# A change to a kernel

A Trainium2 kernel in Tile. Each change is traced through the code before it is run; then its result is given, and at the end why.

## The inputs

From the reference program:

~~~python
D_MODEL = 1024
BATCH = 1
SEQ = 512
DEPTH = 1
N_MIXERS = 2
N_META = 16
FOX_HEADS = 16
FOX_HEAD_DIM = D_MODEL // FOX_HEADS
FOX_Q_BLOCK = 128
HGRN_EXPAND = 128
HGRN_HEADS = D_MODEL // HGRN_EXPAND
HGRN_DK = HGRN_EXPAND
HGRN_DV = D_MODEL // HGRN_HEADS
HGRN_CHUNK = 64
FFN_HIDDEN = -(-8 * D_MODEL // (3 * 256)) * 256
N_FOX = (DEPTH + N_MIXERS - 1) // N_MIXERS
N_HGRN = DEPTH // N_MIXERS
EPS = 1e-6
CHUNK = 64
D_CONV = D_MODEL
CONV_K = 31
SSM_EXPAND = 2
D_INNER = SSM_EXPAND * D_MODEL
SSM_HEADDIM = 64
SSM_HEADS = D_INNER // SSM_HEADDIM
SSM_GROUPS = 4
SSM_HPG = SSM_HEADS // SSM_GROUPS
SSM_STATE = 128
SSM_CONV_K = 4
N_BRANCHES = 2
IN_GLU = 2 * D_CONV
IN_Z = D_INNER
IN_XBC = D_INNER + 2 * SSM_GROUPS * SSM_STATE
IN_DT = SSM_HEADS
IN_GATE = N_BRANCHES * D_MODEL
D_IN_PROJ = IN_GLU + IN_Z + IN_XBC + IN_DT + IN_GATE
MOE_GROUPS = 8
MOE_EXPERTS_PER_GROUP = 8
N_EXPERTS = MOE_GROUPS * MOE_EXPERTS_PER_GROUP
MOE_TOP_K = 2
D_FF_EXPERT = D_MODEL // 2
def setup_inputs(seed=0):
    out = dict(first_inputs(seed))
    for name, value in second_inputs(seed + 1).items():
        if name != "x":
            out[name + "_2"] = value
    return out
def setup_inputs(seed=0):
    import zlib
    import numpy as np
    out = dict(_drawn_inputs(seed))
    spreads = {}
    factors = {'attn_norm': 6.557,
     'ffn_norm': 3.544,
     'fox_q_norm': 8.0,
     'fox_k_norm': 8.0,
     'b_ada_2': 2.958,
     'norm1_g_2': 7.913,
     'cv_dw_b_2': 8.0,
     'cv_ln_g_2': 8.0,
     'cv_ln_b_2': 8.0,
     'ssm_conv_b_2': 8.0,
     'd_skip_2': 168.803,
     'ssm_norm_g_2': 8.0,
     'norm2_g_2': 6.317,
     'b_grp_2': 8.0,
     'b_er_2': 8.0,
     'final_g_2': 23.86}
    for name, (base, spread) in spreads.items():
        noise = np.random.default_rng([zlib.crc32(name.encode()), seed]).standard_normal(out[name].shape)
        drawn = base * np.exp(spread * noise) if base else spread * noise
        out[name] = jnp.asarray(drawn.astype(out[name].dtype))
    for name, factor in factors.items():
        out[name] = (out[name] * factor).astype(out[name].dtype)
    return out
~~~

## The kernel

This version passes the check below. Parts that the changes do not touch are left out, as marked.

~~~python
import itertools
from contextlib import ExitStack
import concourse.bass as bass
import concourse.tile as tile
from concourse import mybir
from concourse._compat import with_exitstack
F32 = mybir.dt.float32
F32R = mybir.dt.float32r
I32 = mybir.dt.int32
U32 = mybir.dt.uint32
AF = mybir.ActivationFunctionType
OP = mybir.AluOpType
# ... lines 13 to 23 left out
class Stream:
    def __init__(self, K, raw, parts, look):
        self.K, self.raw_n, self.parts_n, self.look = K, raw, parts, look
# ... lines 27 to 71 left out
    def fill(self, splits=9):
        i = self.n_get
        while self.n_dma < min(i + self.raw_n, len(self.src)):
            self._dma(self.n_dma)
            self.n_dma += 1
        while self.n_split < min(i + self.look + 1, len(self.src), splits + self.n_get):
            list(self._steps(self.n_split, 1))
            self.n_split += 1
    def get(self, fill=True):
# ... lines 81 to 84 left out
        self.raw.pop(i - 1, None)
        h, l = self.parts.pop(i)
        return h, l, self.raw[i]
class Kern:
# ... lines 89 to 92 left out
        self.ps = p("ps", space=PSUM)
# ... lines 94 to 102 left out
    def bank(self, tag, shape=(128, 512), bufs=None):
        n = {"A": 4, "B": 2, "C": 1, "E": 1}[tag]
        return self.ps.tile(list(shape), F32, name="ps" + tag, tag=tag, bufs=n)
# ... lines 106 to 142 left out
    def flush(self):
        while self.pend:
# ... lines 145 to 159 left out
    def form_b(self, x, nk, nfb, evac, raw_hook=None, halves=False):
# ... lines 161 to 164 left out
        for fb, ts_ in parts:
            acc = {t: self.bank("A") for t in ts_}
# ... lines 167 to 179 left out
    def form_a(self, x, nk, n256, evac, n_last=None):
        xh, xl = x
        for fb in range(n256):
            acc = [self.bank("A") for _ in range(2)]
# ... lines 184 to 252 left out
    def consts(self):
# ... lines 254 to 259 left out
        nc.gpsimd.affine_select(self.ident, self.ones[:, 0:128], pattern=[[-1, 128]], compare_op=OP.is_equal,
                                fill=0.0, base=0, channel_multiplier=1)
# ... lines 262 to 268 left out
        nc.gpsimd.affine_select(m, self.ones[:, 0:128], pattern=[[-1, 128]], compare_op=OP.is_ge,
                                fill=0.0, base=0, channel_multiplier=1)
        nc.vector.tensor_scalar(self.maskr, m, 1.0, -NEG, op0=OP.subtract, op1=OP.mult)
        nc.gpsimd.affine_select(self.tri, self.ones, pattern=[[1, 512]], compare_op=OP.is_ge,
                                fill=0.0, base=0, channel_multiplier=-1)
FILLS = [(s[0], int(s[1])) for s in "v0 g0 v1 g1 v2 g2 g3 v3 g4 g5 g6 g7".split()]
COUNTS = "214421131401113131122243120021003000"
def first_block(K, a, mod):
# ... lines 277 to 305 left out
    b = K.bank("B", (128, KD))
# ... lines 307 to 341 left out
    def meta_norm():
# ... lines 343 to 347 left out
        def fin():
            b = K.bank("B", (128, KD, NM))
# ... lines 350 to 373 left out
    def qk_evac(fb, t, acc):
# ... lines 375 to 378 left out
        def fin():
            qn = got[0]
            b = K.bank("B", (128, 4, 128))
# ... lines 382 to 390 left out
    def raw_hook(fb, kb, raw):
# ... lines 392 to 400 left out
        if kb == 3:
            s4 = K.t2([128, 512])
            nc.scalar.copy(s4, pm)
            def fin():
                b = K.bank("B", (NM, 512))
                nc.tensor.matmul(b, K.gsum, s4, start=True, stop=True)
                kn = qk_norm(b, NM)()
                def fin2():
                    b2 = K.bank("B", (128, 4, NM))
# ... lines 410 to 429 left out
    def logits(w):
        lf = K.t4([16, L])
        pf = K.narrow((w[:, 0:4], w[:, 4:8]), x, 16, K.t2)
        pfm = K.bank("B", (NM, NM))
# ... lines 434 to 447 left out
    def csum1(lf, lft):
        b = K.bank("B", (128, NT + 1, 16))
# ... lines 450 to 454 left out
    def csum2(lft, cT):
# ... lines 456 to 459 left out
        bm = K.bank("B", (16, NM))
# ... lines 461 to 467 left out
    def csum3(cT):
        b = K.bank("B", (128, NT, 16))
# ... lines 470 to 483 left out
    def value(q):
        ms = slice(q * 256, (q + 1) * 256)
        ws = []
        pm = K.bank("B", (128, 256))
# ... lines 488 to 494 left out
        for t in range(NT):
# ... lines 496 to 498 left out
            for kb, (h, l, _) in enumerate(ws):
# ... lines 500 to 505 left out
                if t == 0 and kb:
                    b = K.bank("B", (NM, 256))
# ... lines 508 to 544 left out
    def scores(u):
# ... lines 546 to 548 left out
        sc = [K.bank("A") for _ in range(2)]
        off = 0 if big else NM
        ka, kl = kp[m], kb[m % 2]
        qa = qp.pop(u)
# ... lines 553 to 568 left out
    def soft(u):
        m, i = units[u]
        w = 128 * (i + 1)
        sc = st.pop(u)
# ... lines 573 to 597 left out
    def norm(u):
        m, i = units[u]
        w = 128 * (i + 1)
        P, rs, rm = st.pop(u)
# ... lines 602 to 607 left out
    def ptrans(u):
        m, i = units[u]
        P = st.pop(u)
# ... lines 611 to 613 left out
        for g in range(0, len(blks), 4):
# ... lines 615 to 617 left out
            b = K.bank("B", (128, 4, 128))
# ... lines 619 to 631 left out
    def pv(u):
        m, i = units[u]
        pt, ptm = st.pop(u)
# ... lines 635 to 653 left out
    def put_o():
        m = whole.pop(0)
# ... lines 656 to 660 left out
    def need(*f):
        while len(fills) > sum(nf[FILLS.index(f) + 1:]):
            next(fills.pop(0))
# ... lines 664 to 674 left out
    while K.pend:
        if len(fills) > sum(nf[1:]):
            next(fills.pop(0))
        K.tick()
    for u in range(nu + 4):
# ... lines 680 to 694 left out
        for _ in range(min(int(COUNTS[u]), len(fills))):
            next(fills.pop(0))
# ... lines 697 to 701 left out
    while whole:
        put_o()
    while fills:
        next(fills.pop(0))
# ... lines 706 to 710 left out
    K.form_b(K.X, KD, 2, norm_evac(K, gain), halves=True)
    K.flush()
def norm_evac(K, gain):
# ... lines 714 to 716 left out
    def evac(fb, t, acc):
# ... lines 718 to 727 left out
        if fb == 1 and t % 2:
            rr = K.tiny([128, 2])
            def scale():
# ... lines 731 to 734 left out
                two.extend((n[t - 1 + e], K.diag(rr[:, e:e + 1]), t - 1 + e) for e in range(2))
# ... lines 736 to 745 left out
def ffn(K, a, mix):
# ... lines 747 to 749 left out
    for half, n in ((0, 6), (1, 5)):
        g = {}
        def evac(m, acc):
# ... lines 753 to 757 left out
            else:
                j = 2 * q + e - 2
                y = K.t2([128, S])
                nc.vector.tensor_tensor(y, g.pop(j), acc, op=OP.mult)
                K.split(hh[:, j], hl[:, j], y)
        if half == 0 and mix:
            mods, credit = mod_steps(K, a), [0.0]
            def tick():
                credit[0] += MOD_RATE
                while credit[0] >= 1:
# ... lines 768 to 787 left out
    K.scb = K.con.tile([128, KD], F32, name="scb")
    K.mod = K.dr.tile([6 * D], F32, name="mod")
# ... lines 790 to 797 left out
        nc.vector.tensor_scalar(K.scb, th, 0.5, None, op0=OP.mult)
    K.later(20, fin)
def mod_steps(K, a):
# ... lines 801 to 823 left out
    for r in range(3):
        acc = [K.tp.tile([128, D], F32, name="row", tag="row", bufs=K.nrow) for _ in range(2)]
        for k in range(KD):
            for i in range(2):
                load()
                c, w = K.scb[:, k:k + 1], raws.pop(0)
# ... lines 830 to 834 left out
        K.later(3, lambda r=r, acc=acc: sums(r, acc))
# ... lines 836 to 838 left out
def mixer_consts(K, a):
# ... lines 840 to 851 left out
    K.cols = c.tile([128, 64], F32, name="cols")
    K.cw31 = c.tile([128, 8, 31], F32, name="cw31")
    K.cw4 = c.tile([128, 24, 4], F32, name="cw4")
    n2 = K.const.tile([128, 24], F32, name="n2c")
    K.A2, K.B2 = n2[:, 0:8], n2[:, 8:16]
    def turn():
        b = K.bank("B", (128, 64))
        nc.tensor.transpose(b, st, K.ident[0:64, 0:64])
        nc.scalar.copy(K.cols, b)
        b = K.bank("B", (128, 4, 6))
# ... lines 862 to 866 left out
        b = K.bank("B", (128, 8, 43))
# ... lines 868 to 873 left out
    K.dsk = c.tile([128, 16], F32, name="dsk")
# ... lines 875 to 877 left out
    K.dtb = c.tile([32, 1], F32, name="dtb")
    nc.gpsimd.dma_start(K.dtb, a["dt_bias_2"][0].rearrange("(p o) -> p o", o=1))
    K.alog = c.tile([128, 32], F32, name="alog")
    nc.gpsimd.dma_start(K.alog, a["a_log_2"][0].rearrange("(o n) -> o n", o=1).to_broadcast([128, 32]))
def mixer_in(K, a):
# ... lines 883 to 893 left out
    B1.append(K.big.tile([4, 4, 128], F32R, name="four"))
# ... lines 895 to 897 left out
    def part(fb, t, acc):
# ... lines 899 to 913 left out
        def scale():
# ... lines 915 to 924 left out
            two.extend((qa[t - 1 + e], K.diag(p[:, e:e + 1]), t - 1 + e) for e in range(2))
# ... lines 926 to 944 left out
def mixer(K, a):
# ... lines 946 to 958 left out
    def tick_bg():
        for i in range(2):
            credit[i] += rate[i]
            while credit[i] >= 1:
                credit[i] -= 1
                if bg[i] and next(bg[i][0], 0) == 0:
                    bg[i].pop(0)
    K.on_tick = tick_bg
# ... lines 967 to 999 left out
    def dt1():
        b = K.bank("B", (128, NT, 32))
# ... lines 1002 to 1006 left out
    def dt2():
        b = K.bank("B", (128, NT, 32))
        mm(b, K.tri[:, 0:128], ad, start=True, stop=True)
        s_.activation(nacs, b, AF.Copy, scale=-1.0)
        b = K.bank("B", (128, NT, 32))
# ... lines 1012 to 1051 left out
    def evac_u(q, e, acc):
# ... lines 1053 to 1060 left out
        v_.scalar_tensor_tensor(pad[:, 30:], th, 1.0, hold.pop(m), op0=OP.add, op1=OP.mult)
# ... lines 1062 to 1097 left out
    def ssd(g):
        d = gr[g]
        while not all(i in d for i in range(6)):
# ... lines 1101 to 1113 left out
        b = K.bank("B", (128, 4, 128))
# ... lines 1115 to 1118 left out
        b = K.bank("B", (128, 3, 128))
# ... lines 1120 to 1126 left out
        def xtr(c):
            b = K.bank("B", (128, 8, 64))
# ... lines 1129 to 1151 left out
        def seg(m):
            for e in range(2):
                r = 2 * m + e
                b = K.bank("B", (128, 4, 128))
# ... lines 1156 to 1169 left out
        def out(m):
# ... lines 1171 to 1175 left out
            Wt.pop(2 * m), Wt.pop(2 * m + 1)
# ... lines 1177 to 1179 left out
            E = Eb.pop(m)
# ... lines 1181 to 1208 left out
        while ("z", 0) not in d:
# ... lines 1210 to 1215 left out
        while ("z", 1) not in d:
# ... lines 1217 to 1221 left out
        while ("z", 2) not in d:
# ... lines 1223 to 1225 left out
        while ("z", 3) not in d:
# ... lines 1227 to 1269 left out
        def f():
            also()
            next(gen, None)
        K.on_tick = f
# ... lines 1274 to 1276 left out
    def tick_ssd():
        tick_bg()
        if not cur and ready:
            cur.append(ready.pop(0))
        credit[2] += rate[2]
        while credit[2] >= 1:
            credit[2] -= 1
            if cur and next(cur[0], 0) == 0:
                cur.pop()
    def finish(g):
        while isinstance(gr[g], dict):
            K.tick()
    K.on_tick = tick_ssd
# ... lines 1290 to 1294 left out
    def ln():
        while bg[0] or bg[1]:
# ... lines 1297 to 1333 left out
        while gr:
# ... lines 1335 to 1341 left out
    for kind, g in MIX:
# ... lines 1343 to 1353 left out
        else:
            finish(g)
            K.form_a(lists(gr.pop(g)), 4, 4, evac_w(g))
# ... lines 1357 to 1361 left out
    while bg[0] or bg[1]:
# ... lines 1363 to 1365 left out
    K.on_tick = None
# ... lines 1367 to 1372 left out
    K.form_a((K.Cols([u[0] for u in uu]), K.Cols([u[1] for u in uu])), KD, 4, evac_cv)
# ... lines 1374 to 1377 left out
NOV = 32
UNITS = (2, 4, 2, 4, 2, 4, 2, 4, 2, 4, 2, 4, 2, 4, 2, 4, 4, 4, 4, 4)
NU = len(UNITS)
# ... lines 1381 to 1385 left out
def small(K, shape, dt=F32):
    return K.rk.tile(list(shape), dt, name="sm", tag="sm", bufs=18)
def interleaved(x, n):
    return x.rearrange("p (h c k) -> p h k c", h=2, k=n)
def moe_consts(K, a):
# ... lines 1391 to 1398 left out
    K.cb = P("cb", (128, 72))
    p_.dma_start(K.cb[:, 0:8], a["b_grp_2"][0].rearrange("(o n) -> o n", o=1).to_broadcast([128, 8]))
    p_.dma_start(K.cb[:, 8:72], a["b_er_2"][0].rearrange("(o n) -> o n", o=1).to_broadcast([128, 64]))
    K.G2 = P("G2", (128, D))
    p_.dma_start(K.G2, K.mod[5 * D:6 * D].rearrange("(o n) -> o n", o=1).to_broadcast([128, D]))
    K.iof = P("iof", (128, 128))
    p_.iota(K.iof, pattern=[[1, 128]], base=0, channel_multiplier=0, allow_small_or_imprecise_dtypes=True)
    K.ioc = P("ioc", (128, 1))
    p_.iota(K.ioc, pattern=[[0, 1]], base=0, channel_multiplier=1, allow_small_or_imprecise_dtypes=True)
    K.trs = P("trs", (128, 128), F32R)
    p_.tensor_tensor(K.trs, K.tri[:, 0:128], K.ident, op=OP.subtract)
    K.onr = P("onr", (128, 128), F32R)
# ... lines 1411 to 1418 left out
        v_.tensor_tensor(K.cb, K.cb, b, op=OP.add)
# ... lines 1420 to 1422 left out
    K.wr = wr
    K.lg = P("lg", (128, NT, 72))
    K.tot = P("tot", (128, NT, NE), F32R)
    nt = lambda name: P(name, (128, NT))
    K.gm, K.m1, K.m2 = [P(name, (128, NT, 8)) for name in ("gm", "m1", "m2")]
    K.el = P("el", (128, NT, 8))
    K.wt = [nt("wt0"), nt("wt1")]
    K.o0 = rk.tile([128, NT, 128], F32, name="o0", tag="o0", bufs=1)
    K.Z = rk.tile([128, KD, S], F32, name="z")
    K.gb = []
    K.keys, K.okeys, K.places = [P(name, (128, NT, 2)) for name in ("keys", "okeys", "places")]
    K.key, K.okey, K.place = [[x[:, :, n] for n in range(2)] for x in (K.keys, K.okeys, K.places)]
    K.eid = P("eid", (128, NT, 2))
    K.rks = P("rks", (128, NT, 2))
    K.comb = P("comb", (NE, 1))
    K.offc = P("offc", (NE, 1))
    p_.tensor_scalar(K.offc, K.ioc[0:NE], FIRST, AHEAD, op0=OP.is_lt, op1=OP.mult)
    p_.tensor_tensor(K.offc, K.offc, K.ioc[0:NE], op=OP.subtract)
def mix_out(K, a):
# ... lines 1442 to 1448 left out
    def turn(t, fb):
        b = K.bank("B", (128, 4, 128))
# ... lines 1451 to 1515 left out
    K.form_b(K.X, KD, 2, evac, lambda *_: K.R and K.R.fill(ahead.pop(0)), halves=True)
# ... lines 1517 to 1574 left out
def ranks(K):
# ... lines 1576 to 1585 left out
    for n in (2, 4):
        us = [u for u in range(NU) if UNITS[u] == n]
        while us:
            d = us[1] - us[0] if len(us) > 1 else 1
            m = 1
            while m < len(us) and us[m] - us[m - 1] == d:
                m += 1
            nc.gpsimd.iota(first[:, RANK[us[0]]:RANK[us[0]] + m * n].rearrange("p (m n) -> p m n", n=n),
                           pattern=[[128 * d, m], [128 // n, n]], base=128 * us[0] + 4096 * (n == 2),
# ... lines 1595 to 1606 left out
    v_.tensor_reduce(K.comb, first, axis=AX.X, op=OP.add)
# ... lines 1608 to 1611 left out
    K.lst = K.cb[:, 0:NE].bitcast(I32)
    v_.tensor_copy(K.lst, b[:, 0])
# ... lines 1614 to 1629 left out
def first_gather(K, ts):
    mm = K.nc.tensor.matmul
    for k in range(KD):
        new = k == 4 * len(K.gb)
        if new:
            K.gb.append(K.bank("A", (128, 4, 128)))
# ... lines 1636 to 1640 left out
def places(K, o, rel, ts, tile=None):
# ... lines 1642 to 1658 left out
    v_.tensor_tensor(ex, K.el, bc(K.m1), op=OP.subtract)
# ... lines 1660 to 1671 left out
    v_.tensor_tensor(K.wt[0], es, dn, op=OP.mult)
    v_.tensor_tensor(K.wt[1], x2, dn, op=OP.mult)
class Ring:
    def __init__(self, K, a):
        self.K, self.a = K, a
        self.order = [(u, w, h, i) for u, n in enumerate(UNITS) for w in ("w1_2", "w3_2", "w2_2") for h in range(2)
                      for i in range(n)]
        self.reg = {}
        self.slots = []
# ... lines 1681 to 1687 left out
        pool, bufs = self.slots[n % len(self.slots)]
        return pool.tile(shape, F32, name="we", tag="we", bufs=bufs)
    def matrix(self, u, w, i):
# ... lines 1691 to 1693 left out
        if (u, i) not in self.reg:
            r = RANK[u] + i
            self.reg[u, i] = self.K.nc.sync.value_load(self.K.lst[0:1, r:r + 1], min_val=0, max_val=NE - 1)
        return a[0, bass.ds(self.reg[u, i], 1)].rearrange("o r f -> (o r) f")
    def fill(self, now=99):
        end = min(self.n + now, len(self.order))
        while self.n < end and self.n < self.used + len(self.slots):
# ... lines 1701 to 1708 left out
            if u < NU - 1 or w != "w2_2" or h == 0:
# ... lines 1710 to 1719 left out
    def get(self, u, w, h):
        return [self.t.pop((u, w, h, i)) for i in range(UNITS[u])]
# ... lines 1722 to 1724 left out
def moe(K, a, out, mp):
# ... lines 1726 to 1728 left out
    K.tp = mp
    K.n2 = 3
    iof, ioc, wt, key, okey, place, tot = K.iof, K.ioc, K.wt, K.key, K.okey, K.place, K.tot
    A2, B2, G2 = K.A2, K.B2, K.G2
    T = lambda name, shape, dt=F32, n=1: mp.tile(list(shape), dt, name=name, tag=name, bufs=n)
    R = K.R
    def relative(keys, base):
        rel = []
        for n in range(2):
            r = small(K, (128, NT))
            if isinstance(base, float):
                v_.tensor_scalar(r, keys[n], -base, None, op0=OP.add)
            else:
                v_.tensor_scalar(r, keys[n], base, None, op0=OP.subtract)
            rel.append(r)
        return rel
    owb = lambda shape: T("owb", shape, F32, 2)
    def weighted(rel):
        ow = T("ow", (128, NT, 128))
        io = iof
        for t in range(NT):
            b = owb((128, 128))
            v_.tensor_scalar(ow[:, t], io, rel[0][:, t:t + 1], wt[0][:, t:t + 1], op0=OP.is_equal, op1=OP.mult)
            v_.tensor_scalar(b, io, rel[1][:, t:t + 1], wt[1][:, t:t + 1], op0=OP.is_equal, op1=OP.mult)
            p_.tensor_tensor(ow[:, t], ow[:, t], b, op=OP.add)
        return ow
    def chosen(rel):
        o = K.rk.tile([128, NT, 128], F32, name="o0", tag="o0", bufs=1)
        places(K, o, rel, range(NT), owb)
        return o
    def gather(x, o, k):
        b = K.bank("B", (128, 128))
        for t in range(NT):
            mm(b, K.Z[:, k, t * 128:(t + 1) * 128], o[:, t], start=t == 0, stop=t == NT - 1)
        into(x, b, k)
    def into(x, b, k, act=False):
        if act or k % 2:
            s_.activation(x[:, k], b, AF.Identity, scale=A2[:, k:k + 1], bias=B2[:, k:k + 1])
        else:
            v_.tensor_scalar(x[:, k], b, A2[:, k:k + 1], B2[:, k:k + 1], op0=OP.mult, op1=OP.add)
    def slots_T(ow):
        b = K.bank("B", (128, NT, 128))
        for t in range(NT):
            nc.tensor.transpose(b[:, t], ow[:, t], K.ident)
        oT = T("oT", (128, NT, 128), F32R, 2)
        w = T("wsl", (128, 1), F32, 4)
        v_.tensor_scalar(oT, b, 0.0, None, op0=OP.is_gt)
        v_.tensor_reduce(w, b.rearrange("p t n -> p (t n)"), axis=AX.X, op=OP.add)
        return oT, w
    def gated(b1, b3):
        g = K.t2([128, FE])
        s_.activation(g, b1, AF.Silu)
        v_.tensor_tensor(g, g, b3, op=OP.mult)
        return g
    def turn(g, hT):
        b = K.bank("B", (128, 4, 128))
        for i in range(4):
            nc.tensor.transpose(b[:, i], interleaved(g, 2)[:, i // 2, i % 2], K.ident)
        s_.copy(hT, b)
        return hT
    def weighed(b, wsl, f):
        y = K.t2([128, 512])
        v_.scalar_tensor_tensor(y, b, wsl, G2[:, f * 512:(f + 1) * 512], op0=OP.mult, op1=OP.mult)
        return y
    def scaled(b, wsl, f):
        y = weighed(b, wsl, f)
        yh, yl = T("yh", (128, 512), F32R, 2), T("yl", (128, 512), F32R, 2)
        K.split(yh, yl, y)
        return yh, yl
    def add_back(oT, y, t, f, bank=None):
        b = K.bank(bank or "CE"[f])
        for j in range(len(y)):
            mm(b, oT[:, t], y[j], start=j == 0, stop=j == len(y) - 1)
        r = res[:, t, f * 512:(f + 1) * 512]
        v_.tensor_tensor(r, r, b, op=OP.add)
    def unit(u, x, sl, back, fills, early):
        ne = UNITS[u]
        rows = [slice(128 // ne * e, 128 // ne * (e + 1)) for e in range(ne)]
        def step(q, n):
            for _ in range(n):
                if q:
                    q.pop(0)()
        hs = []
        for name in ("w1_2", "w3_2"):
            b = K.bank("A")
            for h in range(2):
                w = R.get(u, name, h)
                for k in range(4):
                    for e, r in enumerate(rows):
                        mm(b[r], x[:, 4 * h + k, r], w[e][:, k], start=h == 0 and k == 0,
                           stop=h == 1 and k == 3)
                R.done(u)
                for f in back[0:1] and back.pop(0):
# ... lines 1822 to 1827 stand in the diff
        step(fills, 1)
        bs = [K.bank("A") for _ in range(2)]
        def third(w, h, f):
            for k in range(2):
                for e, r in enumerate(rows):
                    mm(bs[f][r], hT[:, 2 * h + k, r], w[e][:, k, f * 512:(f + 1) * 512],
                       start=h == 0 and k == 0, stop=h == 1 and k == 1)
        if u == NU - 1:
            w = R.get(u, "w2_2", 0)
            for f in range(2):
                third(w, 0, f)
            step(fills, len(fills))
            oT, wsl = sl[0]
            fin = final()
            next(fin)
            w = R.get(u, "w2_2", 1)
            third(w, 1, 0)
            y = scaled(bs[0], wsl, 0)
            fin.send(lambda t: add_back(oT, y, t, 0, "CEBB"[t]))
            third(w, 1, 1)
            y1 = weighed(bs[1], wsl, 1)
            fin.send(lambda t: add_back(oT, y, t, 0, "CEBB"[t]))
            fin.send(lambda t: add_back(oT.bitcast(F32), (y1,), t, 1, "CEBB"[t]))
            return
        for h in range(2):
            w = R.get(u, "w2_2", h)
            for f in range(2):
                third(w, h, f)
            R.done(u)
            if h == 0:
                step(fills, 1)
        oT, wsl = sl[0]
        step(fills, len(fills))
        ys = [scaled(bs[f], wsl, f) for f in range(2)]
        return [[lambda t=t, f=f: add_back(oT, ys[f], t, f) for f in range(2)] for t in range(NT)]
    def overflow_list():
        b = K.bank("C", (128, NE))
        for t in range(NT):
            mm(b, K.onr, tot[:, t], start=t == 0, stop=t == NT - 1)
        cr = K.lg[:, 1, 0:NE]
        s_.copy(cr, b)
        yield
        b = K.bank("C", (NE, 128))
        nc.tensor.transpose(b, cr, K.ident)
        nov = K.tiny([NE, 1])
        cc, cap = K.tiny([NE, 1]), K.tiny([NE, 1])
        v_.tensor_scalar(cap, K.comb, 4096.0, None, op0=OP.is_ge)
        v_.tensor_scalar(cap, cap, 32.0, 32.0, op0=OP.mult, op1=OP.add)
        v_.tensor_tensor(cc, b[:, 0:1], cap, op=OP.subtract)
        for j in range(4):
            q = nov if j == 0 else K.tiny([NE, 1])
            v_.tensor_scalar(q, cc, float(128 * j), None, op0=OP.is_gt)
            if j:
                v_.tensor_tensor(nov, nov, q, op=OP.add)
        yield
        b = K.bank("C", (NE, 1))
        mm(b, K.trs[0:NE, 0:NE].bitcast(F32), nov, start=True, stop=True)
        ce, cx = K.tiny([NE, 1]), K.tiny([NE, 1])
        s_.copy(cx, b)
        v_.tensor_tensor(ce, cx, nov, op=OP.add)
        vals = K.lg[0:NE, 0, 0:2 * NOV + 1]
        ind = K.t2([NE, NOV])
        io = iof[0:NE, 0:NOV]
        v_.tensor_scalar(ind, io, cx, None, op0=OP.is_ge)
        v_.scalar_tensor_tensor(ind, io, ce, ind, op0=OP.is_lt, op1=OP.mult)
        v_.tensor_scalar(vals[:, 0:NOV], ind, ioc[0:NE], None, op0=OP.mult)
        bs = vals[:, NOV:2 * NOV]
        v_.tensor_scalar(bs, io, cx, 128.0, op0=OP.subtract, op1=OP.mult)
        of = K.tiny([NE, 1])
        v_.scalar_tensor_tensor(of, ioc[0:NE], 1024.0, cap, op0=OP.mult, op1=OP.add)
        v_.scalar_tensor_tensor(bs, bs, of, ind, op0=OP.add, op1=OP.mult)
        v_.tensor_copy(vals[:, 2 * NOV:], nov)
        yield
        b = K.bank("C", (128, 2 * NOV + 1))
        mm(b, K.onr[0:NE].bitcast(F32), vals, start=True, stop=True)
        base, lst = K.lg[:, 2, 0:NOV], K.lg[:, 3, 0:NOV].bitcast(I32)
        cnt = T("cnt", (128, 1), I32)
# ... lines 1905 to 1914 stand in the diff
                n = 2 if w == "w2_2" else 4
                t = K.t2([128, 512])
                src = a[w][0, bass.ds(e, 1)].rearrange("o (h p k) f -> h k (o p) f", h=2, k=n)
                nc.sync.dma_start(t, src[r // n, r % n, :, f * 512:(f + 1) * 512])
                return t
            rel = relative(okey, base[:, bass.ds(i, 1)])
            o = chosen(rel)
            x = T("xe", (128, KD, 128), F32, 2)
            for k in range(KD):
                gather(x, o, k)
            oT, wsl = slots_T(weighted(rel))
            hs = []
            for name in ("w1_2", "w3_2"):
                b = K.bank("A")
                for k in range(KD):
                    mm(b, x[:, k], load(name, k, 0), start=k == 0, stop=k == KD - 1)
                hs.append(b)
            hT = turn(gated(*hs), T("ow", (128, 4, 128)))
            bs = []
            for f in range(2):
                b = K.bank("A")
                for k in range(4):
                    mm(b, hT[:, k], load("w2_2", k, f), start=k == 0, stop=k == 3)
                bs.append(b)
            for f in range(2):
                y = scaled(bs[f], wsl, f)
                for t in range(NT):
                    add_back(oT, y, t, f)
    def final():
        fg = R.spare()[:, 0]
        p_.dma_start(fg, a["final_g_2"].rearrange("(o n) -> o n", o=1).to_broadcast([128, D]))
        s_.activation(K.tiny([128, 1]), K.eps, AF.Sqrt)
        two = [R.spare() for _ in range(2)]
        ys = [two[t // 2][:, t % 2] for t in range(NT)]
        ss = K.tiny([128, 2, NT])
        r = K.tiny([128, NT])
        fs = [slice(0, 512), slice(512, D)]
        for t in range(NT):
            if t % 2 == 0:
                add = yield
            add(t)
            x, y = res[:, t, fs[0]], ys[t][:, fs[0]]
            s_.activation(y, x, AF.Square, accum_out=ss[:, 0, t:t + 1])
            p_.tensor_tensor(y, x, fg[:, fs[0]], op=OP.mult)
            p_.tensor_scalar(ss[:, 0, t:t + 1], ss[:, 0, t:t + 1], 1.0 / D, EPS, op0=OP.mult, op1=OP.add)
        add = yield
        for t in range(NT + 1):
            if t < NT:
                add(t)
                s_.activation(ys[t][:, fs[1]], res[:, t, fs[1]], AF.Square, accum_out=ss[:, 1, t:t + 1])
                q = r[:, t:t + 1]
                s_.activation(q, ss[:, 1, t:t + 1], AF.Sqrt, bias=ss[:, 0, t:t + 1], scale=1.0 / D)
            if t:
                y, q = ys[t - 1], r[:, t - 1:t]
                v_.reciprocal(q, q)
                s_.activation(y[:, fs[0]], y[:, fs[0]], AF.Copy, scale=q)
                v_.scalar_tensor_tensor(y[:, fs[1]], res[:, t - 1, fs[1]], q, fg[:, fs[1]], op0=OP.mult, op1=OP.mult)
                nc.sync.dma_start(out[0, (t - 1) * 128:t * 128], y)
        yield
    def prepare(u):
        x = T("xe", (128, KD, 128), F32, 2)
        m, sl = [], []
        def start():
            m.append(relative(place, 128.0 * u))
            m.append(chosen(m[0]))
        def step(k):
            gather(x, m[1], k)
            if k == 3:
                m.append(weighted(m[0]))
        def turn():
            sl.append(slots_T(m.pop()))
        return [start] + [lambda k=k: step(k) for k in range(KD)] + [turn], x, sl
    R.fill(12 * FIXED - R.n)
    x, sl, ow = T("xe", (128, KD, 128), F32, 2), [], []
    rest = enumerate(first_gather(K, range(2, NT)))
    def first():
        i, b = next(rest)
        for e in range(4):
            into(x0, b[:, e], 4 * i + e, i == 0)
    def slots():
        weights(K)
        ow.append(weighted(key))
    def turn0():
        sl0.append(slots_T(ow.pop()))
    x0, sl0 = x, sl
    first()
    next(K.order)
    R.fill()
    ovl = []
# ... lines 2004 to 2015 stand in the diff
        early, fills = steps[:1], steps[1:]
        more = []
        if u == 0:
            fills[2:2] = [turn0]
            more, fills[5:9] = fills[5:9], []
        elif u < 5:
            fills.append(lambda: next(ov, 0))
        back = unit(u, x, sl, back, fills, early)
        if more:
            back[0][0:0] = more
        x, sl = nx, nsl
@with_exitstack
def fused_kernel(ctx: ExitStack, tc: tile.TileContext, a, out, dbg=None, stage=9):
    nc = tc.nc
    ctx.enter_context(tc.manual_schedule())
    K = Kern(ctx, tc)
    K.consts()
    W = K.W = Stream(K, 4, 3, 2)
    w = a["fox_w_in"][0]
    W.add_b(w[:, 0:2 * D], 4, 0, KD)
    for kind, m in FILLS:
        if kind == "v":
            W.add_a(w, 2 * D + m * 256, 1, KD)
        else:
            W.add_c(w, 3 * D + m * 128, 1)
    W.add_b(a["fox_w_out"][0], 2, 0, KD, True)
    wi, wo = a["ffn_w_in"][0], a["ffn_w_out"][0]
    for j0, n in ((0, 6), (6, 5)):
        for j in range(j0, j0 + n):
            W.add_a(wi, j * 256, 1, KD)
            W.add_a(wi, FH + j * 256, 1, KD)
        W.add_b(wo, 2, 2 * j0, 2 * n, j0 > 0)
    if stage > 2:
        wi = a["w_in_2"][0]
        def add_u(j):
            W.add_a(wi, j * 256, 1, KD)
            W.add_a(wi, D + j * 256, 1, KD)
        def add_p(g):
            W.add_a(wi, 4096 + g * 512, 2, KD)
            W.add_bc(wi[:, 6144 + g * 128:6272 + g * 128], wi[:, 6656 + g * 128:6784 + g * 128], KD)
        for kind, g in MIX:
            if kind == "u":
                add_u(g)
            elif kind == "p":
                add_p(g)
            elif kind == "z":
                W.add_a(wi, 2048 + g * 512, 2, KD)
            elif kind == "c":
                W.add_a(wi, 7200, 4, KD)
            else:
                W.add_a(a["w_ssm_out_2"][0][g * 512:(g + 1) * 512], 0, 4, 4)
        W.add_a(wi, 7200 + D, 4, KD)
        W.add_a(a["w_cv_out_2"][0], 0, 4, KD)
        W.add_b(a["w_mix_out_2"][0], 2, 0, KD, True)
    K.n4, K.n2, K.nrow = 3, 3, 1
    with tc.tile_pool(name="big", bufs=1) as K.big:
        K.tp = K.big
        first_block(K, a, stage > 2)
    def dump():
        for t in range(NT):
            nc.sync.dma_start(out[0, t * 128:(t + 1) * 128], K.res[:, t])
    K.resp = ctx.enter_context(tc.tile_pool(name="resp", bufs=1, side="right"))
    K.res = K.resp.tile([128, NT, D], F32, name="res")
    with tc.tile_pool(name="big2", bufs=1) as K.big:
        K.tp = K.big
        K.n4, K.n2, K.nrow = 8, 5, 3
        fox_out(K, a)
        if stage == 1:
            return dump()
        ffn(K, a, stage > 2)
        if stage == 2:
            return dump()
    with tc.tile_pool(name="big3", bufs=1) as K.big:
        K.ng = 38
        K.taps = {'u': (1.5, 1.5, 1), 'p': (0.1, 0.8, 1), 'z': (2, 1.25, 1), 'w': (1.5, 1, 0.5), 'c': (2.5, 0.25, 1)}
        mixer(K, a)
    right = lambda name: ctx.enter_context(tc.tile_pool(name=name, bufs=1, side="right", reuse_waits="tile"))
    K.rk = right("rk")
    K.R = None
    if stage > 3:
        K.R = Ring(K, a)
        K.R.add(right("ring"), 6, 0)
    with tc.tile_pool(name="big4", bufs=1, reuse_waits="tile") as K.big:
        K.tp = K.big
        K.n4, K.n2, K.nrow = 2, 4, 1
# ... lines 2101 to 2111 left out
_INS = [
# ... lines 2113 to 2116 left out
    'w1_2', 'w3_2', 'w2_2', 'final_g_2',
# ... lines 2118 to 2139 left out
~~~

## The check

Each version is built for the chip and then run in the instruction-level simulator with its race detector on. The run must end, and the outputs must be finite and agree with the reference within bounds. A version can fail by a data race, a semaphore race, a deadlock, NaN or inf, wrong values, a read of memory that it has not written, or a refusal by the build. The simulator fills memory that was never written with NaN and refuses most reads of bytes that still belong to an earlier tile. Tile gives a tile its slot at its first write; tiles of one tag take their slots in the order in which the code first writes them, while other ready work may be reordered; a deadlock over slots is found when the kernel is built.

## Change 1, to the kernel above

~~~diff
--- before.py
+++ after.py
@@ -1822,6 +1822,11 @@
                     f()
             step(early, 1)
             hs.append(b)
+            if u == NU - 1 and name == "w1_2":
+                while back:
+                    for f in back.pop(0):
+                        f()
+                overflow(*ovl)
         g = gated(*hs)
         step(fills, 1)
         hT = turn(g, K.t2([128, 4, 128]))
@@ -1905,10 +1910,9 @@
         v_.tensor_copy(base, b[:, NOV:2 * NOV])
         v_.tensor_copy(lst, b[:, 0:NOV])
         v_.tensor_copy(cnt, b[:, 2 * NOV:])
-        ovl.extend((base, lst, cnt))
-        yield
-    def overflow(base, lst, cnt):
-        n_ov = nc.values_load(cnt[0:1, 0:1], min_val=0, max_val=NOV)
+        ovl.extend((base, lst, nc.values_load(cnt[0:1, 0:1], min_val=0, max_val=NOV)))
+        yield
+    def overflow(base, lst, n_ov):
         with tc.If(n_ov > 0), tc.For_i(0, n_ov, 1) as i:
             e = nc.sync.value_load(lst[0:1, bass.ds(i, 1)], min_val=0, max_val=NE - 1)
             def load(w, r, f):
@@ -2004,12 +2008,6 @@
     ov = overflow_list()
     back = [[first], [slots]]
     for u in range(NU):
-        if u == NU - 1:
-            for q in back:
-                for f in q:
-                    f()
-            back = []
-            overflow(*ovl)
         steps, nx, nsl = [], None, None
         if u + 1 < NU:
             steps, nx, nsl = prepare(u + 1)
~~~

### Trace

1. The diff, hunk by hunk.
 - Hunk 1: inside `unit`, after the first pass of `for name in ("w1_2", "w3_2")`, and only when `u == NU - 1`, it empties `back` and calls `overflow(*ovl)`. It touches tag A (4 banks) with `hs[0]` live, tags B, C and E, `t2`, `xe`, `ow`, `owb`, `oT`, `wsl`, `yh`/`yl`, `o0`, `sm` and `res`.
 - Hunk 2: `nc.values_load(cnt[0:1, 0:1], ...)` moves from `overflow` to the fourth part of `overflow_list`. `ovl` now carries the loaded value instead of `cnt`, and `overflow` takes `n_ov`.
 - Hunk 3: the flush of `back` and the overflow call ahead of the last unit are removed.

2. Is `ovl` filled before the call? `overflow_list` has four parts: `cr`, `nov`, `vals`, then the lists. The loop appends `next(ov, 0)` when `u` is not 0 and `u < 5`, so u = 1, 2, 3 and 4 run parts 1, 2, 3 and 4. `step(fills, len(fills))` before `ys` drains the fills in each of those units. After u = 4, `ovl` holds `(base, lst, n_ov)`, three items for three parameters. The call comes at u = 19.

3. Names: `unit` is defined above `overflow`, and `ovl` is assigned below both. All are locals of `moe`, so the closure resolves them at call time, after `ovl = []` has run. There is no unbound name.

4. Does the early load read written bytes? `v_.tensor_copy(cnt, b[:, 2 * NOV:])` stands immediately before the load. Column 2*NOV = 64 of the 65-column bank holds the sum of `nov` over experts, as before. The engines that load `cnt[0:1, 0:1]` depend on that DVE copy, and Tile tracks this read-after-write. Tag `cnt` has one slot and no later printed tile uses the tag. The value cannot go stale, since `cnt` is never rewritten.

5. Can the early load make a wait cycle at u = 4? All engines take the value there, in their own order. Its producers are the C-bank matmul, written before it, and DVE copies. Does any C bank stay occupied? `back` has NT = 4 entries, one popped per half of w1 and w3, so every `add_back` of the preceding unit precedes this fill. The C bank is then free once DVE has read it. `mm` for `vals` precedes the load on PE. No cycle appears.

6. The register now lives from u = 4 to u = 19 on each engine. On sync it sits beside `self.reg[u, i]`, one per expert of the units being prefetched. It is one register more per engine. The Trainium skill does not say how many registers there are. The code shows no dynamic loop between u = 4 and u = 19 that would rewrite it. A small doubt stays here.

7. `back` at u = 19. `unit(18)` returns four entries of two closures. In w1 of u = 19, h = 0 pops t = 0 and h = 1 pops t = 1. The new `while back` then runs t = 2 and t = 3. In w3, `back[0:1] and back.pop(0)` gives an empty list, so nothing runs twice. All four rows receive both halves of `ys`. `unit` returns None at the end of the last unit, and `more` is empty there, so nothing indexes it.

8. Tag A, the crowded one. Are four banks enough with one held?
 - `hs[0]` is written by w1 of u = 19 and is not read until `gated(*hs)`, after the loop. That takes one bank.
 - In the body, `b` for w1 and `b` for w3 take two more: three held. `gated(*hs)` reads and frees both: one held.
 - `bs[0]` makes two and `bs[1]` makes three. Both are read by `scaled`. The peak is three of four.
 - If slots were taken in strict rotation, the order hs0, w1, w3, bs0, bs1 would bring bs1 back to the slot of `hs[0]`, whose reader stands after the loop. That would deadlock.
 - Tile is described as allocating from a free pool at first write, so bs1 takes the bank freed by the body's w1 or w3. The suspicion closes on that rule.
 - After the loop, w3 takes one (two held). `gated` frees both, and `bs = [K.bank("A") for _ in range(2)]` fits.

9. Is the accumulation in `hs[0]` complete before the loop's matmuls? `stop=h == 1 and k == 3` has been issued before `hs.append(b)`. The loop's `start=k == 0` clears written-bits only in its own bank and the quadrants it writes, and live tiles do not share a bank. The sum in `hs[0]` is data, and no matmul adds to it later. It stays intact.

10. The other tags while the loop stands inside the last unit:
 - `xe`, 2 slots: `x` of u = 19 holds one, since w3 still needs it, and the body takes one. `x` of u = 18 was last read in its w3.
 - `oT`, 2 slots: `sl[0]` of u = 19 holds one. The `oT` of u = 18 is free after the flushed `add_back`, and the body takes that one.
 - `wsl`, 4 slots: one for u = 19, one in the body.
 - `yh`/`yl`, 2 slots each: both of u = 18's pairs are read by the flush before the body writes.
 - `t2`, `K.n2 = 3`: no `t2` tile of u = 19 exists yet, since `g` and `hT` come after the loop. Inside, `g` and the loads come and go.
 - `ow`, 1 slot: `weighted` is read by `slots_T` before `T("ow", (128, 4, 128))` is written. `o0` is rewritten after the gathers of u = 19 have read theirs.
 None waits on a reader behind the loop.

11. The ring. Before the loop, `R.get` and `R.done` have run for both w1 halves of u = 19; `w3_2` and `w2_2` tiles may be in flight. The body uses `K.t2` loads and never calls `R`. The slot being refilled belonged to w1 tiles whose matmuls precede it, and Tile orders that. Lines inside `Ring.fill` are left out, and the body does not depend on them.

12. The conditional. PE writes `hs[0]` before the `If` and ACT reads it after, on both the taken and skipped paths. This dependence spans the block. Tile draws it from access history, as with any tile, and the block is a discrete unit, so the w3 matmuls do not move into it. The loop's back edge drains and barriers before it resets semaphores.

13. `res` and the numbers. The u = 18 adds, then the overflow adds, then the u = 19 adds is the same order as before. `final()` is started after w3 and the first half of w2, so it reads `res` only after the loop. `base`, `lst` and `K.Z` have no printed later writer between u = 4 and u = 19. Operand kinds and shapes are unchanged.

14. Weighing. The riskiest new access is `hs[0]` kept alive across a loop that allocates four A banks. It closes because `gated(*hs)` in the body frees two before `bs[1]` is written, given free-pool allocation. The remaining doubts are slot choice at loops and the longer register lifetime. The forecast is that the build finds a schedule and the outputs agree with the reference; a deadlock over tag A is the likeliest way to be wrong.

Verdict before the run: it passes the check (chance of passing: 82 in 100).

### Result

The version deadlocked.

~~~text
DeadlockException: Deadlock detected!
Tile psA_18793 (needed by I-18679, BassTileConditionalBlock from kernel.py::1916) is waiting for a slot of tag 'A' of pool 'ps' (bufs=4); only 1 of that tag's slots is held (by psA_18594), but this control-flow block can't start until as many are free as its body uses.
If the tiles on a line above must be live at the same time, raise bufs= for their tag or give some of them another tag.
  line 2134, in kernel: with _tile.TileContext(nc) as tc:
~~~

## Trying a fix

The message stops the conditional block at line 1916, `with tc.If(n_ov > 0)`: it needs psA_18793 of tag 'A' (bufs=4), while psA_18594 holds one slot. By the order of the code the holder is `hs[0]` of the last unit, written by the w1 pass and read only by `gated(*hs)` behind the block. The body names four A banks: two in `hs`, two in `bs`. The block asks before its start for every slot that its body uses, so 4 + 1 exceeds 4; step 8 counted only simultaneously live tiles. Calling `overflow(*ovl)` after w1 set this off. The repair must cut the body's A use to at most three. Tags C and E are already used there by `add_back`, and `scaled(bs[f], ...)` reads each bank before `add_back` needs that tag. Waiting until after `gated` would instead hold a `t2` tile.

~~~diff
--- before.py
+++ after.py
@@ -1937,5 +1937,5 @@
             bs = []
             for f in range(2):
-                b = K.bank("A")
+                b = K.bank("CE"[f])
                 for k in range(4):
                     mm(b, hT[:, k], load("w2_2", k, f), start=k == 0, stop=k == 3)
~~~

The body now uses two A banks, and three are free beside `hs[0]`. C serves `bs[0]` and then the f = 0 adds; E serves `bs[1]` and then the f = 1 adds, so each single slot is read before its next writer. The flush empties both tags before the block. Shapes and sums stay the same. The remaining risks are another tag's count at the block's start and the longer life of `n_ov`; both look small. Chance of passing: 85 in 100.

The patched version passed the check.

The pass bears out that two A banks in the body fit beside `hs[0]`; whether three would fit was not tested, and the patched version was not run on a chip. The patch cures the fault for the check and keeps the change's placement. "The repair must cut the body's A use" is too strong: by the message's rule, moving `hs[0]` to a tag freed for it should serve too, though that was not run.

## Why change 1 failed

The deciding rule comes from the message: before a control-flow block starts, as many slots of each tag must be free as its body uses for the tiles that it first writes. Three A slots were free and the body never holds more than two A tiles at once, so the failure also shows that a slot which the body itself would free does not lower that count. Before the change, `overflow(*ovl)` stood ahead of `unit` for the last unit, where no A tile of that unit was live and `scaled` had read the last ones of the unit before, so all four slots could be free.

On a chip. The build stops while the instructions are being ordered, so no program exists and nothing reaches a chip.

The trace in hindsight. Step 8 went wrong. It found "The peak is three of four" and closed because "bs1 takes the bank freed by the body's w1 or w3". It answered strict rotation but never asked what has to be free when the block starts. Step 12 had "the block is a discrete unit" and applied it only to the w3 matmuls, not to slots.

Everything to be counted was printed: the body's `K.bank("A")` calls, `"A": 4` in `bank`, and `hs[0]` live across the call. Step 10 has the same gap in method, though its counts for `xe`, `oT` and `wsl` still fit: one held and one used, against 2, 2 and 4. Step 14 named tag A as the likeliest failure, yet called the access closed.

To carry over. When a `tc.If` or loop block is moved to where a tile is live across it, add the tiles of that tag which its body writes (up to the tag's slots) to those held outside, and do not credit slots that the body itself frees.
